# A change to a kernel

A Trainium2 kernel in raw Bass. Each change is traced through the code before it is run; then its result is given, and at the end why.

## The inputs

From the reference program:

~~~python
D_MODEL = 1024
BATCH = 1
SEQ = 2048
DEPTH = 1
PLE_DIM = 256
RWKV_HEADS = 8
RWKV_HEAD_DIM = 64
RWKV_WIDTH = RWKV_HEADS * RWKV_HEAD_DIM
DECAY_LORA = 64
AAA_LORA = 64
MV_LORA = 32
GATE_LORA = 128
LNX_EPS = 64e-5
SWA_Q_HEADS = 8
SWA_KV_HEADS = 2
SWA_HEAD_DIM = 64
SWA_GROUP = SWA_Q_HEADS // SWA_KV_HEADS
SWA_WIDTH = SWA_Q_HEADS * SWA_HEAD_DIM
SWA_KV_WIDTH = SWA_KV_HEADS * SWA_HEAD_DIM
WINDOW = 128
BLOCK = 128
ATTN_SCALE = 1.0 / math.sqrt(SWA_HEAD_DIM)
REL_BUCKETS = 32
REL_MAX_DIST = 128
MIX_WIDTH = RWKV_WIDTH + SWA_WIDTH
D_FF = 4 * D_MODEL
NORM_EPS = 1e-6
RWKV_COLS = 3 * RWKV_WIDTH + DECAY_LORA + AAA_LORA + GATE_LORA
SWA_COLS = SWA_WIDTH + 2 * SWA_KV_WIDTH
IN_COLS = RWKV_COLS + SWA_COLS
kernel_name = "hymba_rwkv7_swa_sink_hybrid"
_drawn_inputs = setup_inputs
def setup_inputs(seed: int = 0) -> dict:
    key = jax.random.key(seed)
    ks = iter(jax.random.split(key, 40))
    f32 = jnp.float32
    def nrm(shape, scale):
        return jax.random.normal(next(ks), shape, f32) * scale
    def gain(shape):
        return 1.0 + nrm(shape, 0.05)
    L, Lm1 = DEPTH, DEPTH - 1
    return {
        "x": nrm((BATCH, SEQ, D_MODEL), 1.0),
        "p": nrm((DEPTH, BATCH, SEQ, PLE_DIM), 1.0),
        "norm_mix_g": gain((L, D_MODEL)),
        "w_in": nrm((L, D_MODEL, IN_COLS), D_MODEL ** -0.5),
        "mu_shift": jax.random.uniform(next(ks), (L, RWKV_COLS), f32),
        "w0": jax.random.uniform(next(ks), (L, RWKV_WIDTH), f32, -5.0, 0.0),
        "w_up": nrm((L, DECAY_LORA, RWKV_WIDTH), 0.1),
        "a0": nrm((L, RWKV_WIDTH), 0.1),
        "a_up": nrm((L, AAA_LORA, RWKV_WIDTH), 0.5 * AAA_LORA ** -0.5),
        "g_up": nrm((L, GATE_LORA, RWKV_WIDTH), GATE_LORA ** -0.5),
        "vres_down": nrm((Lm1, D_MODEL, MV_LORA), D_MODEL ** -0.5),
        "mu_vres": jax.random.uniform(next(ks), (Lm1, MV_LORA), f32),
        "v0": 1.0 + nrm((Lm1, RWKV_WIDTH), 0.1),
        "vres_up": nrm((Lm1, MV_LORA, RWKV_WIDTH), 0.5 * MV_LORA ** -0.5),
        "k_k": 0.85 + nrm((L, RWKV_WIDTH), 0.05),
        "k_a": 1.0 + nrm((L, RWKV_WIDTH), 0.05),
        "r_k": nrm((L, RWKV_HEADS, RWKV_HEAD_DIM), 0.1),
        "lnx_g": gain((L, RWKV_WIDTH)),
        "lnx_b": nrm((L, RWKV_WIDTH), 0.01),
        "sinks": nrm((L, SWA_Q_HEADS), 1.0),
        "rel_bias": nrm((REL_BUCKETS, SWA_Q_HEADS), 0.5),
        "w_out": nrm((L, MIX_WIDTH, D_MODEL), MIX_WIDTH ** -0.5),
        "norm_mlp_g": gain((L, D_MODEL)),
        "w_ff_up": nrm((L, D_MODEL, D_FF), D_MODEL ** -0.5),
        "w_ff_down": nrm((L, D_FF, D_MODEL), D_FF ** -0.5),
        "ple_proj": nrm((L, PLE_DIM, D_MODEL), PLE_DIM ** -0.5),
        "ple_norm_g": gain((L, D_MODEL)),
        "ple_gate": nrm((L, D_MODEL, D_MODEL), D_MODEL ** -0.5),
        "final_norm_g": gain((D_MODEL,)),
    }
def setup_inputs(seed=0):
    import zlib
    import numpy as np
    out = dict(_drawn_inputs(seed))
    spreads = {}
    factors = {'w_up': 3.183,
     'a0': 3.799,
     'k_k': 14.715,
     'k_a': 2.73,
     'lnx_g': 3.455,
     'lnx_b': 30.276,
     'sinks': 8.0,
     'ple_norm_g': 3.36,
     'rel_bias': 3.228}
    for name, (base, spread) in spreads.items():
        noise = np.random.default_rng([zlib.crc32(name.encode()), seed]).standard_normal(out[name].shape)
        drawn = base * np.exp(spread * noise) if base else spread * noise
        out[name] = __import__('jax').numpy.asarray(drawn.astype(out[name].dtype))
    for name, factor in factors.items():
        out[name] = (out[name] * factor).astype(out[name].dtype)
    return out
~~~

## The kernel

This version passes the check below. Parts that the changes do not touch are left out, as marked.

~~~python
from contextlib import ExitStack
import numpy as np
import concourse.bass as bass
from concourse import mybir
F32 = mybir.dt.float32
F32R = mybir.dt.float32r
ALU = mybir.AluOpType
ACT = mybir.ActivationFunctionType
AX = mybir.AxisListType
P = 128
SEQ, D, PLE, FF = 2048, 1024, 256, 4096
DK = D // P
TILES = SEQ // P
HEADS, HD = 8, 64
RW = HEADS * HD
PAIRS = RW // P
# ... lines 17 to 29 left out
SUB = 32
LEVELS = 5
SEEN = P // SUB + 1
KEYS = SEEN * SUB
# ... lines 34 to 96 left out
NORM_DVE = [f"{s}{j}" for j in range(TPB) for s in ("inv", "xn")] + upto("lo", DK)
NORM_ACT = [f"{s}{j}" for j in range(TPB) for s in ("ss", "rms")] + upto("hi", DK)
PROJ_PE = upto("z", ZT)
PROJ_ACT = upto("copy", ZT)
PROJ_DVE = [f"{s}{f}" for f in range(RWT) for s in ("first", "diff", "zs", "keep")]
MIX_PE = (["lora", "gate", "norm", "beta", "alpha", "kappa"] + upto("score", 4) + ["bonus", "av", "att0", "mz0", "mz1", "att1",
           "mz2", "mz3", "mz4", "q", "b", "pv", "uw",
           "sa0", "grow0", "sa1", "grow1", "y", "out"])
MIX_ACT = ["tanh", "sig_g", "kk_sq", "sw", "av", "p_inc", "p_inv", "p_exc", "gate", "beta_t", "avt",
           "exp0", "esink0", "exp1", "esink1", "att", "y_rms"]
logits_of = lambda n: [f"{s}{n}" for s in ("logit", "max", "top", "neg", "gap")]
probs_of = lambda n: [f"{s}{n}" for s in ("den", "inv", "probs", "pt")]
level_of = lambda l: [f"{s}{l}" for s in ("z", "up", "m")]
MIX_DVE = (["kk_raw", "cum", "ascale", "kk_max", "kk_inv", "cumx", "kmod", "kka", "v_t", "alpha", "beta", "rk", "kappa", "ends", "rho", "alpha_t", "kappa_t"]
# ... lines 111 to 117 stand in the diff
        out += step(g, "up") + (tail if g == HG - 1 else []) + step(g, "down")
    return out
FIN_PE = (each("out", 2, 4) + upto("turn", DK)
          + per_group(lambda g, s: [f"up{g}_{i}" for i in range(8)] if s == "up" else [f"down{g}_{n}_{j}" for n in range(2) for j in range(4)],
                      ["pt"])
          + each("ple", 2, 4) + upto("xt", DK) + each("gate", 2, 4))
FIN_PE.insert(FIN_PE.index("up0_0") + 1, "inv_row")
for _turned, _last in (("turn0", "out1_3"), ("xt0", "ple1_3")):
    FIN_PE.remove(_turned)
    FIN_PE.insert(FIN_PE.index(_last), _turned)
FIN_ACT = (upto("ss0_", 4) + upto("ss1_", 3) + upto("hi", 4) + ["ss1_3"] + [f"hi{k}" for k in range(4, DK)] + ["rms", "inv_row"]
           + per_group(lambda g, s: [f"{s}{g}_{i}" for i in range(8) for s in ("square", "exact")] if s == "up" else [], upto("p_hi", 2))
           + each("e_copy", 2, 4)[:-1] + ["x2_hi0", "e_copy1_3"] + [f"x2_hi{k}" for k in range(1, DK)] + [f"{s}{j}" for s in ("ess", "erms") for j in range(4)]
           + each("sig", 2, 4))
FIN_DVE = (each("out_add", 2, 4) + upto("lo", 4) + ["ss"] + [f"lo{k}" for k in range(4, DK)] + ["inv"]
           + per_group(lambda g, s: [f"{s}{g}_{i}" for i in range(8) for s in ("relu", "h_lo")] if s == "up"
                       else [f"down_add{g}_{n}_{j}" for n in range(2) for j in range(4)], upto("p_lo", 2))
           + upto("x2_lo", DK) + [f"{s}{j}" for j in range(4) for s in ("einv", "e_norm")]
           + [f"{s}{n}_{j}" for n in range(2) for j in range(4) for s in ("gmul", "x_add")])
END_ACT = upto("sum0_", 4) + ["sum1_0", "rms0"] + [f"{s}{j - (s == 'left')}" for j in range(1, 4) for s in ("sum1_", "rms", "left")] + ["left3"]
END_DVE = upto("gained", 4) + ["rest"] + [f"{s}{j}" for j in range(4) for s in ("inv", "right")]
# ... lines 139 to 152 stand in the diff
    for i, place in enumerate(places):
        while given < place:
            next(fill)
            given += 1
        next(tiles[i // MIX_STEPS])
    for t in tiles:
        assert next(t, None) is None
    for _ in fill:
        pass
def one_after_another(*parts):
    for p in parts:
        yield from p
def whole_program(norm, proj, mix, fin):
    for part in (norm(0), proj(0)):
        for _ in part:
            pass
    side_by_side(one_after_another(proj(1), proj(2), proj(3)), [mix(t) for t in range(TPB)], BESIDE_PROJ)
    for b in range(1, BLOCKS):
        side_by_side(fin(b - 1), [mix(t) for t in range(b * TPB, (b + 1) * TPB)], BESIDE_FIN)
# ... lines 172 to 178 left out
def finish_layer(nc, x, p, mixT, out, params, consts, ple_g, final_g, w_out, w_up, w_down, w_ple, w_gate, first_block):
# ... lines 180 to 182 left out
    with ExitStack() as ctx:
        sb = lambda n, s, d=F32: ctx.enter_context(nc.sbuf_tensor(n, s, d))
        sem = lambda n: ctx.enter_context(nc.semaphore(n))
        ps = ctx.enter_context(nc.psum_tensor("ps", [P, 8, 512], F32))
# ... lines 187 to 207 left out
        v_raw, v_win = sb("v_raw", [P, P // SUB, KEYS]), sb("v_win", [P, SEEN, P])
# ... lines 209 to 215 left out
        pt = work[:, KK:T1 + 1, :].rearrange("p w t -> p (w t)")[:, 4 * KEYS:12 * KEYS].rearrange("p (kv j t) -> p kv j t", kv=2, j=PAIRS)
# ... lines 217 to 225 left out
        ysum, yvar = sb("ysum", [P, HEADS]), sb("yvar", [P, HEADS])
        xx = work[:, SW, :].rearrange("p (o q t) -> p o q t", o=2, q=HEADS)
        avt, xt64 = work[:, CUM, :], work[:, PINV, :].rearrange("p (q t) -> p q t", q=HEADS)
        wT = four(KK)
        sa, y, ysq = work[:, AV, :], work[:, KM, :], work[:, T1, :]
        attT = pp[:, 0, :, :]
        col = lambda n: par[:, PV[n][0]:PV[n][1]]
        cst = lambda n: con[:, CC[n][0]:CC[n][1]]
        ident = cst("ident")
        gain_of = (col("norm_mix_g"), col("norm_mlp_g"))
        over = lambda a, n: a.unsqueeze(2).broadcast_to([a.shape[0], a.shape[1], n])
        tok64 = lambda c: slice(c * CH, (c + 1) * CH)
        held64 = lambda c, a: tok64(c ^ a)
        four_tiles = [(f, a, c) for f in range(PAIRS) for a, c in ((0, 0), (1, 1), (1, 0), (0, 1))]
# ... lines 240 to 245 stand in the diff
        up_bank = lambda g, i: (i + 3) % 4 if g == 0 else i % 4
        last_up = lambda g, bank: 4 + (bank + 1) % 4 if g == 0 else 4 + bank
        ext, oneh = att_mem[0:HEADS, 0:EXT], att_mem[0:BUCKETS + 1, EXT:2 * EXT]
        relb = att_mem[0:BUCKETS + 1, 2 * EXT:2 * EXT + HEADS]
        par_in, con_in, ext_in, mix_in_c, gain_in = sem("par_in"), sem("con_in"), sem("ext_in"), sem("mix_consts_in"), sem("gain_in")
        ident_in, relb_one, ext_ps, ext_sb, row_st, skew_st, bias_in, set_up = (
            sem("ident_in"), sem("relb_one"), sem("ext_ps"), sem("ext_sb"), sem("row_st"), sem("skew_st"), sem("bias_in"), sem("set_up"))
        raw_in = [*raw_in_pair, sem("raw_in2"), sem("raw_in3")]
        w_hi_done, w_lo_done, w_used = sem("w_hi_done"), sem("w_lo_done"), sem("w_used")
        x_tile_in = [sem(f"x_tile_in{j}") for j in range(TPB)]
        z_stored = [sem("z_stored0"), sem("z_stored1")]
        v_in = sem("v_in")
        rw_in, qkv_in, rw_stored, att_stored = sem("rw_in"), sem("qkv_in"), sem("rw_stored"), sem("att_stored")
        x_in, p_in, h_in, out_stored = sem("x_in"), sem("p_in"), first_in, sem("out_stored")
        norm_pe, norm_act, norm_dve = Marks(sem("norm_pe"), NORM_PE), Marks(sem("norm_act"), NORM_ACT), Marks(sem("norm_dve"), NORM_DVE)
        proj_pe, proj_act, proj_dve = Marks(sem("proj_pe"), PROJ_PE), Marks(sem("proj_act"), PROJ_ACT), Marks(sem("proj_dve"), PROJ_DVE)
        mix_pe, mix_act, mix_dve = (Marks(sem("mix_pe"), MIX_PE), Marks(sem("mix_act"), MIX_ACT),
                                              Marks(sem("mix_dve"), MIX_DVE))
# ... lines 264 to 291 left out
        with nc.Block() as block:
            @block.sync
            def _(sp):
# ... lines 295 to 312 left out
                def load_qkv(t):
# ... lines 314 to 320 left out
                    for i in range(P // SUB):
                        m0 = 0 if t else P // SUB - i
                        cols = slice(t * P + (i + m0) * SUB, t * P + (i + SEEN) * SUB)
                        sp.dma_start(v_raw[sub32(i), :, m0 * SUB:], zT[ZT - 1, :, cols].rearrange("(b d) t -> d b t", d=SUB)).then_inc(qkv_in, 16)
# ... lines 325 to 328 left out
                def load_v(t):
                    stored_z(t)
                    for i in range(P // SUB):
                        cols = slice(PADC + t * P + i * SUB, PADC + t * P + (i + 1) * SUB)
                        sp.dma_start(kappa_t[sub32(i), :].rearrange("d (b t) -> d b t", t=SUB),
# ... lines 334 to 356 left out
                        yield
                        if b < BLOCKS - 1 and f in (10, 12, 14, 16):
                            yield
                    if b == 0:
                        sp.wait_ge(set_up, 7)
                        load_qkv(0)
                        load_rw(0)
                        load_v(0)
                def mix(t):
                    for step in range(MIX_STEPS):
                        if step == 13 and t < TILES - 1:
                            sp.wait_ge(*mix_pe.done(t, "att1"))
                            load_qkv(t + 1)
                        if step == 9 and t < TILES - 1:
# ... lines 371 to 383 stand in the diff
                def fin(b):
                    at = 0
                    def chunk():
                        nonlocal at
                        load_weights(fin_chunk(b, at) + 3)
                        at += 1
                    for i in range(8):
                        chunk()
                        yield
                        if i == 0:
                            if b:
                                sp.wait_ge(*fin_dve.done(b - 1, "x_add1_3"))
                            else:
                                sp.wait_ge(*norm_dve.done(BLOCKS - 1, "xn3"))
# ... lines 398 to 450 left out
            def _(pe):
                T = nc.tensor
# ... lines 453 to 459 left out
                def norm_round(b, r):
# ... lines 461 to 465 left out
                    for k in (2 * r, 2 * r + 1):
                        for j in range(TPB):
                            mm = T.transpose(ps[:, norm_bank(b, k), j * P:(j + 1) * P], e[:, j, k * P:(k + 1) * P], ident)
                    mm.then_inc(norm_pe.mark(f"turn{r}"), 1)
                def norm(b):
                    pe.wait_ge(ident_in, 16)
                    for j in range(TPB):
                        pe.wait_ge(*norm_dve.done(b, f"xn{j}"))
                        for k in range(DK):
                            mm = T.transpose(ps[:, norm_bank(b, k), j * P:(j + 1) * P], e[:, j, k * P:(k + 1) * P], ident)
# ... lines 476 to 478 left out
                def proj(b):
                    hi, lo = hT[b % 2]
                    for f in range(ZT):
# ... lines 482 to 486 left out
                        if b == 0 and f == 1:
                            pe.wait_ge(ext_in, 32)
                            pe.wait_ge(relb_one, 1)
                            T.matmul(ps[0:HEADS, M0, 0:EXT], relb, oneh, start=True, stop=True).then_inc(ext_ps, 1)
                        dst = ps[:, f % 2, :]
                        for k in range(DK):
# ... lines 493 to 495 left out
                            mm = T.matmul(dst, wh, hi[:, k, :], start=(k == 0), stop=False)
                            if k == 0:
                                mm.then_inc(w_used, 1)
                            T.matmul(dst, wh, lo[:, k, :], start=False, stop=False)
                            mm = T.matmul(dst, wl, hi[:, k, :], start=False, stop=(k == DK - 1))
# ... lines 501 to 505 left out
                            norm_round(b + 1, f // 2 - 5)
                            yield
                def mix(t):
                    after = lambda marks, step: pe.wait_ge(*marks.done(t, step))
                    pair = lambda h: (h % 2, h // 2)
                    quad = lambda f, a: a * PAIRS + f
                    def scores(r):
                        for j in (2 * r, 2 * r + 1):
                            for i in range(P // SUB):
                                for kv in range(2):
                                    rows = half64(kv)
                                    mm = T.matmul(ps[sub32(i), M1 + kv, (j % 2) * KEYS:(j % 2 + 1) * KEYS], qT[rows, j, sub32(i)],
                                                  kT[rows, i * SUB:i * SUB + KEYS], start=True, stop=True)
                        mm.then_inc(mix_pe.mark(f"att{r}"), 1)
                    def probs_by_values():
# ... lines 521 to 527 stand in the diff
                        for f in range(PAIRS):
                            mm = T.transpose(ps[:, bank, f * P:(f + 1) * P], src[:, f, :], ident)
                        mm.then_inc(mix_pe.mark(name), 1)
                    if t:
                        pe.wait_ge(*mix_dve.done(t - 1, "rw"))
                    else:
                        pe.wait_ge(ext_sb, 1)
                    yield
                    after(mix_act, "sig_g")
                    for f in range(PAIRS):
                        T.matmul(ps[:, M3, f * P:(f + 1) * P], lora[0:HD, f * P:(f + 1) * P], zs[0:HD, 12, :], start=True, stop=True)
                        mm = T.matmul(ps[:, M0, f * P:(f + 1) * P], lora[HD:P, f * P:(f + 1) * P], zs[HD:P, 12, :], start=True, stop=True)
                    mm.then_inc(mix_pe.mark("lora"), 1)
                    for f in range(PAIRS):
                        mm = T.matmul(ps[:, M1, f * P:(f + 1) * P], gup[:, f * P:(f + 1) * P], zs[:, 13, :], start=True, stop=True)
                    mm.then_inc(mix_pe.mark("gate"), 1)
                    after(mix_act, "kk_sq")
                    for f in range(PAIRS):
                        mm = T.matmul(ps[:, M2, 2 * f:2 * f + 2], four(T1)[:, f, :], ones[:, 0:P:HD], start=True, stop=True)
# ... lines 547 to 551 left out
                    after(mix_act, "gate")
# ... lines 553 to 561 left out
                    after(mix_act, "beta_t")
                    after(mix_dve, "alpha_t")
                    after(mix_dve, "kappa_t")
                    for g in range(2):
                        for f in (2 * g, 2 * g + 1):
                            for src, at in ((four(AV), 0), (four(KM), 2 * CH)):
                                for a in range(2):
                                    for c in range(2):
                                        at_f = (f % 2) * 4 * CH + at
                                        mm = T.matmul(ps[tok64(c), M0 + 2 * g + a, at_f:at_f + 2 * CH], src[half64(a), f, tok64(c)],
                                                      pp[half64(a), :, f, tok64(c)], start=True, stop=True)
# ... lines 573 to 579 left out
                    for n in range(2):
                        for a in range(2):
                            mm = T.matmul(ps[half64(a ^ n), M3 if n else M0, PAIRS * HD:], ones[half64(a), half64(a)],
                                          work[half64(a), KK, n * PAIRS * HD:(n + 1) * PAIRS * HD], start=True, stop=True)
                    mm.then_inc(mix_pe.mark("bonus"), 1)
                    for f, a, c in four_tiles:
                        h = 2 * f + a
                        mm = T.matmul(ps[held64(c, a), M3 if a else M0, f * HD:(f + 1) * HD], bm[tok64(c), h, 2, :],
# ... lines 588 to 592 left out
                    for l in range(LEVELS):
                        after(mix_dve, f"m{l}" if l else "yb")
                        for q in range(HEADS):
                            for i in range(4):
                                mm = T.matmul(ps[sub32(i), M0, (l % 2) * 256 + q * SUB:(l % 2) * 256 + (q + 1) * SUB], ax[sub32(i), q, :],
                                              xx[sub32(i), 1, q, :], start=True, stop=True)
# ... lines 599 to 604 left out
                    for h in range(HEADS):
                        a, f = pair(h)
                        q = quad(f, a)
                        for c in range(2):
                            mm = T.matmul(ps[sub32(2 * c + 1), M0, q * SUB:(q + 1) * SUB], bm[sub32(2 * c), h, 0, SUB:], xx[sub32(2 * c), 0, q, :],
                                          start=True, stop=True)
                    mm.then_inc(mix_pe.mark("q"), 1)
                    yield
                    after(mix_dve, "q")
                    for q in range(HEADS):
                        for c in range(2):
                            mm = T.matmul(ps[sub32(2 * c), M0, 256 + q * SUB:256 + (q + 1) * SUB], ax[sub32(2 * c + 1), q, :], xx[sub32(2 * c + 1), 1, q, :],
                                          start=True, stop=True)
                    mm.then_inc(mix_pe.mark("b"), 1)
                    yield
# ... lines 620 to 628 stand in the diff
                            T.matmul(ps[half64(a), M0 + c, f * CH:(f + 1) * CH], alpha_t[tok64(c), h * HD:(h + 1) * HD],
                                     xt64[tok64(c), quad(f, a), :], start=True, stop=True)
                    for f, a, c in four_tiles:
                        h = 2 * f + a
                        mm = T.matmul(ps[held64(c, a), M2 + a, f * HD:(f + 1) * HD], xt64[tok64(c), quad(f, a), :],
                                      avt[tok64(c), h * HD:(h + 1) * HD], start=(f == 0), stop=False)
                    mm.then_inc(mix_pe.mark("uw"), 1)
                    yield
                    def state_grow(c):
                        for h in range(HEADS):
                            a, f = pair(h)
                            dst = ps[half64(a), M0 + c, f * HD:(f + 1) * HD]
# ... lines 641 to 647 stand in the diff
                    for h in range(HEADS):
                        a, f = pair(h)
                        mm = T.matmul(ps[held64(0, a), M2 + a, f * HD:(f + 1) * HD], wT[half64(a), f, tok64(0)], state[half64(a), 0, f, :],
                                      start=False, stop=(f == PAIRS - 1))
                    mm.then_inc(mix_pe.mark("sa0"), 1)
                    for h in range(HEADS):
                        a, f = pair(h)
                        for c in range(2):
                            T.matmul(ps[half64(a), M0 + c, f * HD:(f + 1) * HD], kappa_t[tok64(c), h * HD:(h + 1) * HD],
                                     v_t[tok64(c), h * HD:(h + 1) * HD], start=(f == 0), stop=False)
                    yield
                    after(mix_dve, "sa0")
                    state_grow(0)
                    yield
                    def into_y(f, a, c, stationary, moving, start, stop):
                        return T.matmul(ps[held64(c, a), M2 + a, (PAIRS + f) * HD:(PAIRS + f + 1) * HD], stationary, moving, start=start, stop=stop)
                    after(mix_dve, "state0")
                    for h in range(HEADS):
                        a, f = pair(h)
                        T.matmul(ps[held64(1, a), M2 + a, f * HD:(f + 1) * HD], wT[half64(a), f, tok64(1)], state[half64(a), 1, f, :],
                                 start=False, stop=(f == PAIRS - 1))
                    for f in range(PAIRS):
                        for a, c in ((0, 0), (1, 1), (0, 1), (1, 0)):
                            mm = into_y(f, a, c, pp[half64(a), 1, f, tok64(c)], state[half64(a), c, f, :], f == 0, False)
                    mm.then_inc(mix_pe.mark("sa1"), 1)
                    yield
                    after(mix_dve, "sa1")
                    state_grow(1)
                    pe.wait_ge(*mix_pe.done(t, "sa1"))
                    for rows_of, src in ((3, v_t), (1, sa)):
                        for f, a, c in four_tiles:
                            h = 2 * f + a
                            mm = into_y(f, a, c, bm[tok64(c), h, rows_of, :], src[tok64(c), h * HD:(h + 1) * HD], False, rows_of == 1 and f == PAIRS - 1)
                    mm.then_inc(mix_pe.mark("y"), 1)
# ... lines 682 to 685 left out
                    for f in range(PAIRS):
                        mm = T.transpose(ps[:, M0, f * P:(f + 1) * P], y[:, f * P:(f + 1) * P], ident)
# ... lines 688 to 690 left out
                def fin(b):
# ... lines 692 to 697 left out
                    def by_tokens(s, hi, lo, k0, j, first, final, name, opens):
                        for k in range(2):
                            ah, al = (a[:, k0 + k, j * P:(j + 1) * P] for a in (hi, lo))
                            wh, wl = (w[:, s, k * 512:(k + 1) * 512] for w in (w_hi, w_lo))
                            mm = T.matmul(ps[:, j, :], ah, wh, start=(first and k == 0), stop=False)
                            if opens and k == 0:
                                mm.then_inc(w_used, 1)
                            T.matmul(ps[:, j, :], ah, wl, start=False, stop=False)
                            mm = T.matmul(ps[:, j, :], al, wh, start=False, stop=(final and k == 1))
                        if final:
                            mm.then_inc(fin_pe.mark(name), 1)
                    def turn(name, low, k):
                        if k >= 4:
                            done(fin_dve, f"{low}{(0, 1, 2, 4)[k - 4]}")
                        for j in range(4):
                            mm = T.transpose(ps[:, turn_bank(k), j * P:(j + 1) * P], xr[:, j, k * P:(k + 1) * P], ident)
# ... lines 714 to 734 left out
                    def up_half(s, g, i, half):
                        bank = up_bank(g, i)
                        for k in range(4 * half, 4 * half + 4):
# ... lines 738 to 740 left out
                            mm = T.matmul(ps[:, bank, :], wh, act_hi[:, k, :], start=(k == 0), stop=False)
                            if k == 0:
                                mm.then_inc(w_used, 1)
                            T.matmul(ps[:, bank, :], wh, act_lo[:, k, :], start=False, stop=False)
                            mm = T.matmul(ps[:, bank, :], wl, act_hi[:, k, :], start=False, stop=(k == DK - 1))
# ... lines 746 to 761 left out
                    for g in range(HG):
                        for i in range(8):
# ... lines 764 to 774 left out
                            if g == 0 and i == 0:
                                done(fin_dve, "inv")
                                for j in range(4):
                                    mm = T.transpose(ps[:, 2, j * P:(j + 1) * P], stat[:, 1, j:j + 1].broadcast_to([P, P]), ident)
                                mm.then_inc(fin_pe.mark("inv_row"), 1)
                            yield
                        if g == HG - 1:
# ... lines 782 to 784 left out
                            for k in range(2):
                                for j in range(4):
                                    mm = T.transpose(ps[:, k, j * P:(j + 1) * P], pin[:, j, k * P:(k + 1) * P], ident)
# ... lines 788 to 845 left out
            def _(act):
# ... lines 847 to 883 left out
                def bias_rows(f):
                    if f == 1:
                        act.wait_ge(ext_ps, 1)
                        S.activation(ext, ps[0:HEADS, M0, 0:EXT], ACT.Copy).then_inc(ext_sb, 1)
# ... lines 888 to 893 left out
                    if f == 12:
                        act.wait_ge(skew_st, 16)
                        for i in range(P // SUB):
                            act.dma_start(bias[sub32(i), :, :], bass.AP(skew, P - 1, [[EXT - 1, SUB], [P * EXT, HEADS], [1, KEYS]])).then_inc(bias_in, 16)
# ... lines 898 to 926 left out
                def mix(t):
# ... lines 928 to 931 left out
                    def exps(r):
# ... lines 933 to 935 left out
                        o.then_inc(mix_act.mark(f"exp{r}"), 1)
                        S.activation(esink[:, :], gap[:, :], ACT.Exp).then_inc(mix_act.mark(f"esink{r}"), 1)
                    def copy(step, dst, src, made):
                        after(mix_pe, made)
                        S.activation(dst, src, ACT.Copy).then_inc(mix_act.mark(step), 1)
                    for step in range(MIX_STEPS):
                        if step == 0:
                            act.wait_ge(rw_in, 16 * (t + 1))
                            S.activation(zs[0:HD, 12, :], zs[0:HD, 12, :], ACT.Tanh).then_inc(mix_act.mark("tanh"), 1)
                            S.activation(zs[:, 13, :], zs[:, 13, :], ACT.Sigmoid).then_inc(mix_act.mark("sig_g"), 1)
                            after(mix_dve, "kk_raw")
                            S.activation(work[:, T1, :], work[:, KK, :], ACT.Square).then_inc(mix_act.mark("kk_sq"), 1)
                        if step == 1:
                            after(mix_pe, "lora")
                            for name, dst, bank, base in (("sw", SW, M3, "w0"), ("av", AV, M0, "a0")):
                                for f in range(PAIRS):
                                    o = S.activation(four(dst)[:, f, :], ps[:, bank, f * P:(f + 1) * P], ACT.Sigmoid, bias=col(base)[:, f:f + 1])
                                o.then_inc(mix_act.mark(name), 1)
                        if step == 3:
                            after(mix_dve, "cum")
                            S.activation(pp[:, 1, :, :], four(CUM), ACT.Exp, scale=-DECAY).then_inc(mix_act.mark("p_inc"), 1)
                            S.activation(four(PINV), four(CUM), ACT.Exp, scale=DECAY).then_inc(mix_act.mark("p_inv"), 1)
                            after(mix_dve, "cumx")
                            if t:
                                act.wait_ge(att_stored, 16 * t)
                            S.activation(pp[:, 0, :, :], four(SW), ACT.Exp, scale=-DECAY).then_inc(mix_act.mark("p_exc"), 1)
                            if t:
                                act.wait_ge(*mix_dve.done(t - 1, "rw_gate"))
                            copy("gate", gate[:, :, :], ps[:, M1, :].rearrange("p (f t) -> p f t", f=PAIRS), "gate")
                        if step == 5:
                            copy("beta_t", beta_t[:, :], ps[:, M1, :], "beta")
                        if step == 8:
                            after(mix_pe, "av")
                            of_head = avt.rearrange("p (f a v) -> p a f v", a=2, v=HD)
                            S.activation(of_head[:, 0], ps[:, M0, 0:PAIRS * HD].rearrange("p (f v) -> p f v", f=PAIRS), ACT.Copy)
                            for c in range(2):
                                o = S.activation(of_head[tok64(c), 1], ps[held64(c, 1), M3, 0:PAIRS * HD].rearrange("p (f v) -> p f v", f=PAIRS), ACT.Copy)
                            o.then_inc(mix_act.mark("avt"), 1)
# ... lines 974 to 982 stand in the diff
                def fin(b):
                    done = lambda marks, step: act.wait_ge(*marks.done(b, step))
                    at = 0
                    def chunk(freed=None):
                        nonlocal at
                        high(fin_chunk(b, at) + 1, freed)
                        at += 1
                    def sums(n, j):
                        done(fin_dve, f"out_add{n}_{j}")
                        if n or j:
                            done(fin_act, f"ss{(4 * n + j - 1) // 4}_{(j - 1) % 4}")
                        S.activation(tmp[:, 0, :], xr[:, j, n * 512:(n + 1) * 512], ACT.Square, accum_out=stat[:, 4 + n, j:j + 1]).then_inc(
                            fin_act.mark(f"ss{n}_{j}"), 1)
                    for i in range(8):
# ... lines 997 to 1135 left out
            def _(dve):
# ... lines 1137 to 1152 left out
                def split_mix(b, c):
                    dve.wait_ge(*h_act.done(b, f"hi{c}"))
                    part = slice(2 * c, 2 * c + 2)
# ... lines 1156 to 1197 left out
                def mix(t):
# ... lines 1199 to 1206 left out
                    def logits(n):
                        after(mix_pe, f"att{n}")
                        for kv in range(2):
                            hs = slice(4 * kv + 2 * n, 4 * kv + 2 * n + 2)
                            o = V.scalar_tensor_tensor(logit[:, 2 * kv:2 * kv + 2, :].rearrange("p h t -> p (h t)"), ps[:, M1 + kv, 0:2 * KEYS], HD ** -0.5,
                                                       bias[:, hs, :].rearrange("p h t -> p (h t)"), ALU.mult, ALU.add)
                        if t == 0:
                            o.then_inc(set_up, 1)
                            dve.wait_ge(set_up, 8 + n)
                            for i in range(P // SUB):
                                before = logit[sub32(i), :, 0:P - i * SUB]
# ... lines 1218 to 1222 left out
                        of_round = sink[:, :].rearrange("p (kv r j) -> p kv r j", kv=2, r=2)[:, :, n, :]
                        two = lambda a: a[:, :].rearrange("p (kv j) -> p kv j", kv=2)
# ... lines 1225 to 1228 left out
                    def probabilities(n):
                        after(mix_act, f"esink{n}")
# ... lines 1231 to 1236 left out
                        V.transpose(pt[:, :, 2 * n:2 * n + 2, :].rearrange("p kv j t -> p kv (j t)"), logit.rearrange("p (kv j) t -> p kv (j t)", kv=2)).then_inc(mix_dve.mark(f"pt{n}"), 1)
                    def chunk_of_sa(c):
                        after(mix_pe, f"sa{c}")
                        for a in range(2):
                            key = over(knorm[tok64(c), :].rearrange("p (f a) -> p a f", a=2)[:, a], HD)
                            o = V.tensor_tensor(sa[tok64(c), :].rearrange("p (f a v) -> p a f v", a=2, v=HD)[:, a],
                                                ps[held64(c, a), M2 + a, 0:PAIRS * HD].rearrange("p (f v) -> p f v", f=PAIRS), key, ALU.mult)
                        o.then_inc(mix_dve.mark(f"sa{c}"), 1)
                    def chunk_of_state(c):
                        after(mix_pe, f"grow{c}")
                        V.tensor_tensor(grow, ps[:, M0 + c, 0:PAIRS * HD].rearrange("p (f v) -> p f v", f=PAIRS), state[:, c, :, :],
                                        ALU.add).then_inc(mix_dve.mark(f"grow{c}"), 1)
                        own(f"grow{c}")
                        V.tensor_tensor(state[:, 1 - c, :, :], grow, ends[:, :, c:c + 1].broadcast_to([P, PAIRS, HD]), ALU.mult).then_inc(
                            mix_dve.mark(f"state{c}"), 1)
# ... lines 1252 to 1254 left out
                    for step in range(MIX_STEPS):
# ... lines 1256 to 1258 left out
                        if step == 2:
                            after(mix_act, "sw")
# ... lines 1261 to 1263 left out
                            after(mix_act, "av")
# ... lines 1265 to 1282 left out
                        if step == 4:
                            after(mix_act, "p_exc")
# ... lines 1285 to 1304 left out
                        if step == 7:
                            for n in range(4):
                                after(mix_pe, f"score{n}")
                                h0 = 4 * (n // 2) + n % 2
                                V.tensor_tensor(bm[:, h0:h0 + 3:2, :, :].rearrange("p h a t -> p h (a t)"),
                                                ps[:, M0 + n, :].rearrange("p (h x) -> p h x", h=2),
                                                cst("score_mask").unsqueeze(1).broadcast_to([P, 2, 4 * CH]), ALU.mult).then_inc(mix_dve.mark(f"mask{n}"), 1)
                        if step == 8:
                            own("mask3")
                            own("kk_inv")
                            for i in range(4):
                                at = (i % 2) * SUB
                                o = V.tensor_tensor(xx[sub32(i), 1, :, :].rearrange("p (a f) t -> p f a t", a=2),
                                                    bm[sub32(i), :, 0, at:at + SUB].rearrange("p (f a) t -> p f a t", a=2),
                                                    over(knorm[sub32(i), :], SUB).rearrange("p (f a) t -> p f a t", a=2), ALU.mult)
                            o.then_inc(mix_dve.mark("init"), 1)
                        if 8 <= step < 8 + LEVELS:
                            l = step - 8
                            if l:
                                after(mix_pe, f"mz{l - 1}")
                                V.tensor_tensor(xx[:, 1, :, :], ps[:, M0, ((l - 1) % 2) * 256:((l - 1) % 2) * 256 + 256].rearrange("p (q t) -> p q t", q=HEADS), xx[:, 1, :, :],
# ... lines 1326 to 1332 left out
                        if step == 8:
                            after(mix_pe, "bonus")
                            after(mix_act, "avt")
                            if t:
                                dve.wait_ge(*mix_dve.done(t - 1, "rw_gate"))
                            bonus = lambda rows, n: ps[rows, M3 if n else M0, PAIRS * HD:].rearrange("p (f t) -> p f t", t=P)
                            V.tensor_tensor(yb[:, 0:2, :], bonus(slice(0, P), 0), v[:, 0:2, :], ALU.mult)
                            for a in range(2):
                                o = V.tensor_tensor(yb[half64(a), 2:4, :], bonus(half64(1 - a), 1), v[half64(a), 2:4, :], ALU.mult)
# ... lines 1342 to 1345 left out
                        if step == 9:
                            dve.wait_ge(qkv_in, 16 * (2 + P // SUB) * (t + 1))
                            if t:
                                dve.wait_ge(*mix_pe.done(t - 1, "pv"))
                            V.transpose(v_win[:, :, :].rearrange("p m (b d) -> p m b d", d=SUB), v_raw[:, :, :].rearrange("p b (m t) -> p m b t", t=SUB)).then_inc(
# ... lines 1351 to 1356 left out
                        if step == 8 + LEVELS:
                            after(mix_pe, f"mz{LEVELS - 1}")
                            V.tensor_tensor(xx[:, 1, :, :], ps[:, M0, 0:256].rearrange("p (q t) -> p q t", q=HEADS), xx[:, 1, :, :],
# ... lines 1360 to 1368 left out
                                            cst("half_sel").rearrange("p (h t) -> p h t", h=2).unsqueeze(1).broadcast_to([P, HEADS, 2, SUB]),
                                            ALU.mult).then_inc(mix_dve.mark("xt64"), 1)
                        if step == 14:
                            after(mix_pe, "q")
                            for c in range(2):
                                rows = sub32(2 * c + 1)
                                o = V.tensor_copy(ax[rows, :, :], ps[rows, M0, 0:256].rearrange("p (q t) -> p q t", q=HEADS))
                            o.then_inc(mix_dve.mark("q"), 1)
                        if step == 14:
                            probabilities(1)
                        if step == 15:
                            after(mix_pe, "b")
                            own("xt64")
                            for c in range(2):
# ... lines 1383 to 1399 stand in the diff
                            V.tensor_scalar(ysum[:, :], ysum[:, :], 1.0 / HD, None, ALU.mult).then_inc(mix_dve.mark("y_mean"), 1)
                            own("y_mean")
                            of_head = lambda rows, a: (ps[rows, M2 + a, PAIRS * HD:].rearrange("p (f v) -> p f v", f=PAIRS),
                                                       over(ysum[rows, :].rearrange("p (f a) -> p a f", a=2)[:, a], HD))
                            y_head = y.rearrange("p (f a v) -> p a f v", a=2, v=HD)
                            V.tensor_tensor(y_head[:, 0], *of_head(slice(0, P), 0), ALU.subtract)
                            for c in range(2):
                                o = V.tensor_tensor(y_head[tok64(c), 1], *of_head(held64(c, 1), 1), ALU.subtract)
                            o.then_inc(mix_dve.mark("y"), 1)
# ... lines 1409 to 1423 stand in the diff
                                o = V.tensor_scalar(rw[:, f, :], ps[:, M0, f * P:(f + 1) * P], ln[:, 0, f:f + 1], ln[:, 1, f:f + 1], ALU.mult, ALU.add)
                            o.then_inc(mix_dve.mark("rw"), 1)
                            own("rw")
                            V.tensor_tensor(rw[:, :, :], rw[:, :, :], yb[:, :, :], ALU.add).then_inc(mix_dve.mark("rw_yb"), 1)
                            own("rw_yb")
                            after(mix_act, "gate")
                            V.tensor_tensor(rw[:, :, :], rw[:, :, :], gate[:, :, :], ALU.mult).then_inc(mix_dve.mark("rw_gate"), 1)
                        yield
                def fin(b):
                    done = lambda marks, step: dve.wait_ge(*marks.done(b, step))
                    half = lambda n: slice(n * 512, (n + 1) * 512)
                    at = 0
                    def chunk():
                        nonlocal at
# ... lines 1438 to 1555 left out
def pack(inputs):
    f = lambda n: np.ascontiguousarray(inputs[n])
    per_feature = lambda a: np.asarray(a).reshape(-1, P).T
# ... lines 1559 to 1605 left out
~~~

## The check

Each version is built for the chip and then run in the instruction-level simulator with its race detector on. The run must end, and the outputs must be finite and agree with the reference within bounds. A version can fail by a data race, a semaphore race, a deadlock, NaN or inf, wrong values, a read of memory that it has not written, or a refusal by the build. The simulator fills memory that was never written with NaN and refuses most reads of bytes that still belong to an earlier tile. The race detector takes semaphore waits and drains, with what follows from them, as order. Queue order serves between TensorE's matmuls and transposes, except in the row-tile case below; on another engine it does not order a compute instruction's write after an earlier compute instruction's read, whatever the distance. It also counts as data races, when nothing orders them, two engines on one PSUM bank and 32-partition quadrant, reads included; two matmuls from different row tiles of one tiling mode into one bank and quadrant; and two Pool instructions in which different Q7 cores both read or both write the same 16 partitions, the cores being counted from each operand's start partition. A wait on an engine's compute instruction covers its earlier compute instructions. Most reads of SBUF or PSUM bytes last written under another tensor's name are refused, padding included.

## Change 1, to the kernel above

~~~diff
--- before.py
+++ after.py
@@ -111,7 +111,7 @@
            + upto("mask", 4) + ["init", "up0", "m0", "yb", "corner"] + logits_of(0) + level_of(1) + ["v_turn"] + level_of(2) + probs_of(0) + level_of(3) + logits_of(1)
            + level_of(4) + [f"z{LEVELS}", "inv_t", "inv", "xt64", "q"] + probs_of(1)
            + ["b", "wT", "sa0", "grow0", "state0", "sa1", "y_sum", "y_mean", "y", "y_sq", "grow1", "state1", "y_var", "y_inv", "y_norm", "rw", "rw_yb", "rw_gate"])
-MIX_STEPS = 26
+MIX_STEPS = 25
 def per_group(step, tail):
     out = []
     for g in range(HG):
@@ -139,14 +139,14 @@
 LAST_ACT = upto("fss", 4) + upto("frms", 4)
 LAST_DVE = [f"{s}{j}" for j in range(4) for s in ("finv", "fout")]
 FIN_CHUNKS = 8 + HG * 16 + 2 + 8
-BESIDE_PROJ = (4, 6, 6, 9, 9, 11, 13, 14, 15, 17, 19, 21, 22, 24, 25, 26, 27, 28, 30, 31, 32, 34, 35, 35, 37, 39, 39, 40, 40, 41, 42,
-               43, 44, 44, 45, 46, 47, 48, 49, 51, 52, 53, 54, 55, 56, 57, 58, 59, 61, 61, 63, 65, 65, 66, 66, 68, 68, 72, 72, 74,
-               75, 77, 78, 79, 80, 81, 82, 83, 84, 84, 85, 85, 86, 87, 88, 88, 90, 91, 91, 92, 92, 93, 95, 97, 97, 98, 99, 101, 103,
-               104, 105, 107, 108, 109, 110, 110, 111, 111, 112, 113, 115, 117, 118, 119)
-BESIDE_FIN = (0, 2, 2, 3, 3, 6, 6, 8, 11, 13, 19, 23, 25, 27, 29, 30, 32, 33, 34, 35, 36, 37, 39, 39, 41, 41, 42, 42, 42, 46, 46,
-               47, 47, 48, 49, 50, 52, 53, 55, 57, 59, 60, 62, 63, 64, 65, 66, 67, 69, 70, 71, 71, 72, 73, 73, 73, 78, 78, 78, 79,
-               80, 82, 84, 85, 87, 89, 91, 93, 95, 96, 97, 98, 100, 101, 104, 104, 105, 105, 106, 106, 106, 110, 110, 111, 112, 112,
-               113, 115, 116, 119, 121, 123, 127, 129, 132, 133, 134, 137, 138, 143, 146, 148, 149, 154)
+BESIDE_PROJ = (4, 6, 6, 9, 9, 11, 13, 14, 15, 17, 19, 21, 22, 24, 25, 26, 27, 30, 31, 32, 34, 35, 35, 37, 39, 39, 40, 40, 41, 42,
+               43, 44, 44, 45, 46, 47, 48, 49, 51, 52, 53, 54, 56, 57, 58, 59, 61, 61, 63, 65, 65, 66, 66, 68, 68, 72, 72, 74,
+               75, 77, 78, 79, 80, 81, 82, 83, 84, 85, 85, 86, 87, 88, 88, 90, 91, 91, 92, 92, 93, 95, 97, 97, 98, 99, 101, 103,
+               104, 105, 107, 108, 109, 110, 111, 111, 112, 113, 115, 117, 118, 119)
+BESIDE_FIN = (0, 2, 2, 3, 3, 6, 6, 8, 11, 13, 19, 23, 25, 27, 29, 30, 32, 34, 35, 36, 37, 39, 39, 41, 41, 42, 42, 42, 46, 46, 47,
+              47, 48, 49, 50, 52, 53, 55, 57, 59, 60, 62, 64, 65, 66, 67, 69, 70, 71, 71, 72, 73, 73, 73, 78, 78, 78, 79, 80, 82,
+              84, 85, 87, 89, 91, 93, 95, 97, 98, 100, 101, 104, 104, 105, 105, 106, 106, 106, 110, 110, 111, 112, 112, 113, 115,
+              116, 119, 121, 123, 127, 129, 132, 134, 137, 138, 143, 146, 148, 149, 154)
 def side_by_side(fill, tiles, places):
     assert len(places) == MIX_STEPS * len(tiles)
     given = 0
@@ -240,6 +240,7 @@
         half64 = lambda a: slice(a * HD, (a + 1) * HD)
         sub32 = lambda i: slice(i * SUB, (i + 1) * SUB)
         M0, M1, M2, M3 = 4, 5, 6, 7
+        AT_PV = slice(3 * P, 4 * P)
         hT = ((h_hi, h_lo), (act_hi, act_lo))
         norm_bank = lambda b, k: 2 + k % 2 if b else k
         turn_bank = lambda k: (0, 1, 2, 3, 0, 1, 2, 0)[k]
@@ -371,13 +372,13 @@
                             sp.wait_ge(*mix_pe.done(t, "gate"))
                             sp.wait_ge(*mix_dve.done(t, "yb"))
                             load_rw(t + 1)
-                        if step == 18:
+                        if step == 17:
                             sp.wait_ge(*mix_act.done(t, "att"))
                             sp.dma_start(mixT[PAIRS:, :, t * P:(t + 1) * P].rearrange("f p t -> p f t"), attT).then_inc(att_stored, 16)
-                        if step == 22 and t < TILES - 1:
+                        if step == 21 and t < TILES - 1:
                             sp.wait_ge(*mix_pe.done(t, "grow1"))
                             load_v(t + 1)
-                        if step == 25:
+                        if step == 24:
                             sp.wait_ge(*mix_dve.done(t, "rw_gate"))
                             sp.dma_start(mixT[0:PAIRS, :, t * P:(t + 1) * P].rearrange("f p t -> p f t"), rw[:, :, :]).then_inc(rw_stored, 16)
                         yield
@@ -521,7 +522,7 @@
                         for m in range(SEEN):
                             for i in range(P // SUB):
                                 for kv in range(2):
-                                    mm = T.matmul(ps[half64(kv), M0 + i, 0:P], v_win[sub32(i), m, half64(kv)],
+                                    mm = T.matmul(ps[half64(kv), M0 + i, AT_PV], v_win[sub32(i), m, half64(kv)],
                                                   pt[sub32(i), kv, :, m * SUB:(m + 1) * SUB], start=(m == 0), stop=(m == SEEN - 1))
                         mm.then_inc(mix_pe.mark("pv"), 1)
                     def tokens_major(name, bank, src):
@@ -620,9 +621,7 @@
                     after(mix_dve, "b")
                     after(mix_dve, "pt1")
                     probs_by_values()
-                    yield
                     after(mix_dve, "xt64")
-                    after(mix_act, "att")
                     for h in range(HEADS):
                         a, f = pair(h)
                         for c in range(2):
@@ -641,7 +640,7 @@
                             mm = T.matmul(dst, beta_t[tok64(c), h * HD:(h + 1) * HD], sa[tok64(c), h * HD:(h + 1) * HD],
                                           start=False, stop=(f == PAIRS - 1))
                         mm.then_inc(mix_pe.mark(f"grow{c}"), 1)
-                    after(mix_dve, "wT")
+                    after(mix_act, "att")
                     pe.wait_ge(set_up, 7)
                     if t:
                         pe.wait_ge(*mix_dve.done(t - 1, "state1"))
@@ -974,9 +973,10 @@
                         if step in (9, 12):
                             exps(step // 12)
                         if step == 16:
+                            after(mix_dve, "wT")
                             copy("att", attT.rearrange("p j (i t) -> p i j t", i=P // SUB),
-                                 ps[:, M0:M0 + P // SUB, 0:P].rearrange("p i (j t) -> p i j t", j=PAIRS), "pv")
-                        if step == 22:
+                                 ps[:, M0:M0 + P // SUB, AT_PV].rearrange("p i (j t) -> p i j t", j=PAIRS), "pv")
+                        if step == 21:
                             after(mix_dve, "y_var")
                             S.activation(yvar[:, :], yvar[:, :], ACT.Sqrt, scale=1.0 / HD, bias=lnx_eps[:, 0:1]).then_inc(mix_act.mark("y_rms"), 1)
                         yield
@@ -1383,17 +1383,17 @@
                                 rows = sub32(2 * c)
                                 o = V.tensor_copy(xt64[rows, :, SUB:], ps[rows, M0, 256:512].rearrange("p (q t) -> p q t", q=HEADS))
                             o.then_inc(mix_dve.mark("b"), 1)
-                        if step == 17:
+                        if step == 16:
                             after(mix_pe, "uw")
                             V.tensor_copy(wT.rearrange("p f (c t) -> p c f t", c=2),
                                           ps[:, M0:M0 + 2, 0:256].rearrange("p c (f t) -> p c f t", f=PAIRS)).then_inc(mix_dve.mark("wT"), 1)
+                        if step == 17:
+                            chunk_of_sa(0)
                         if step == 18:
-                            chunk_of_sa(0)
+                            chunk_of_state(0)
                         if step == 19:
-                            chunk_of_state(0)
+                            chunk_of_sa(1)
                         if step == 20:
-                            chunk_of_sa(1)
-                        if step == 21:
                             after(mix_pe, "y")
                             V.tensor_reduce(ysum[:, :].rearrange("p (f a) -> p f a", a=2), y_ps, AX.X, ALU.add).then_inc(mix_dve.mark("y_sum"), 1)
                             own("y_sum")
@@ -1409,15 +1409,15 @@
                             own("y")
                             V.tensor_tensor(ysq, y, y, ALU.mult).then_inc(mix_dve.mark("y_sq"), 1)
                             chunk_of_state(1)
-                        if step == 22:
+                        if step == 21:
                             own("y_sq")
                             V.tensor_reduce(yvar[:, :], ysq.rearrange("p (h v) -> p h v", h=HEADS), AX.X, ALU.add).then_inc(mix_dve.mark("y_var"), 1)
-                        if step == 23:
+                        if step == 22:
                             after(mix_act, "y_rms")
                             V.reciprocal(yvar[:, :], yvar[:, :]).then_inc(mix_dve.mark("y_inv"), 1)
                             own("y_inv")
                             V.tensor_tensor(y3, y3, over(yvar[:, :], HD), ALU.mult).then_inc(mix_dve.mark("y_norm"), 1)
-                        if step == 24:
+                        if step == 23:
                             after(mix_pe, "out")
                             dve.wait_ge(rw_stored, 16 * t) if t else None
                             for f in range(PAIRS):
~~~

### Trace

1. The hunks in order.
 - `MIX_STEPS` goes 26 to 25.
 - `BESIDE_PROJ` and `BESIDE_FIN` are shortened.
 - `AT_PV = slice(3 * P, 4 * P)` is added, PSUM columns 384:512.
 - SP: the att store moves 18 to 17, `load_v(t + 1)` 22 to 21, the rw store 25 to 24.
 - PE: `probs_by_values` writes `M0 + i` at `AT_PV`.
 - PE: the `yield` and `after(mix_act, "att")` before uw go.
 - PE: `after(mix_dve, "wT")` before sa0 becomes `after(mix_act, "att")`.
 - ACT: the att copy first waits for wT and reads `AT_PV`; y_rms moves to 21.
 - DVE: wT and everything after it move one step earlier.

2. List lengths. `side_by_side` asserts `len(places) == MIX_STEPS * len(tiles)`, which is 25 * 4 = 100. `BESIDE_PROJ` rows hold 30 + 28 + 28 + 14 = 100. `BESIDE_FIN` rows hold 31 + 29 + 25 + 15 = 100. Both match and neither decreases anywhere.

3. Generator lengths. SP, ACT and DVE loop over `range(MIX_STEPS)`, so each yields 25 times. PE loses exactly one yield, and the passing version needed 26, so it yields 25. `assert next(t, None) is None` holds.

4. Does the renumbering drop or reorder a step? The DVE marks run b (15), wT (16), sa0 (17), grow0/state0 (18), sa1 (19), y_sum to state1 (20), y_var (21), y_inv/y_norm (22), rw (23). That is the tail of `MIX_DVE` unchanged. Step 16 had no printed DVE branch before, and the `if` blocks stand in ascending order. The ACT tail stays att, y_rms. The PE mark order pv, uw, sa0, grow0, sa1, grow1, y is unchanged.

5. Is there a cycle among the new waits? PE emits pv and uw with waits on b, pt1 and xt64 only. DVE wT waits for uw. ACT att waits for wT and pv. PE sa0 waits for att. The chain is uw, wT, att, sa0, and none of the first three waits for sa0. SP at 17 waits for att, made at 16; SP at 21 waits for grow1, made in PE's segment that feeds DVE step 20. y_rms at 21 waits for y_var, issued by DVE at 21 without needing y_rms; y_inv at 22 needs y_rms. All engines share one place list, so the fill chunks keep the same relative order. No cycle.

6. Can pv at 384:512 overwrite live PSUM data?
 - M0: "b" writes 256:512, and DVE copies it out under mark b. PE has `after(mix_dve, "b")` before pv.
 - M1, M2: logits occupy 0:2*KEYS = 0:320, read by DVE before pt1, which PE waits for.
 - M3: the bonus at 256:512 is read for yb, an earlier DVE mark than b; avt's ACT read of M3 was waited for by DVE at step 8, before b.

 The new columns are free in all four banks.

7. Do pv and uw collide on columns? uw writes `M0 + c` at `f * CH`, 0:256, and `M2 + a` at `f * HD`, 0:256. pv ends in 384:512, so they are disjoint. uw's starts clear written-bits for the whole bank, pv's columns included. The Trainium skill, on PSUM, says first_mm clears bits over a bank × quadrants and leaves data it does not write readable. pv's last accumulation (`m == SEEN - 1` = 4) is issued before uw, and matmuls complete in program order, so no later pv matmul needs those bits. In the opposite direction, pv's `start=(m == 0)` comes before any uw group opens. No value is lost.

8. Row tiles. No wait now stands between pv and uw. pv has K = 32 rows `sub32(i)`, M = 64 columns; uw has K = 64 rows `tok64(c)`, M = 64. In M1, pv comes from rows 32:64 (i = 1) and uw from rows 64:128 (c = 1), into the same quadrants. Is this the row-tile race? The check counts different row tiles of one tiling mode; a 32-row tile and a 64-row tile are two modes. The Trainium skill's PSUM page likewise reports the error for row tiles of one tiling mode, and does not say that a change of mode collides. The byte ranges are disjoint too. Within pv, row tile i goes to its own bank `M0 + i`. Within uw, M0 and M1 each see one row tile c, and in `M2 + a` the row tile c goes to `held64(c, a)`, separate quadrants. This stays the most exposed place, though the stated rule does not reach it.

9. The removed wT wait. sa0 takes rows `half64(a)` into `held64(0, a)` of `M2 + a`. For a = 1 that is row tile 64:128, where uw used 0:64 in the same mode. A completed-uw wait is required here. PE's att wait provides it: att follows ACT's wT wait, which follows DVE's uw wait. The same chain orders PE's read of `wT` after DVE's write. Closed by `after(mix_act, "att")`.

10. Bank conflicts during the att copy. ACT reads banks 4 to 7 over all quadrants.
 - PE: uw is complete (through wT), and sa0, the kappa matmuls and `into_y` all sit below the att wait. `into_y` writes 256:512 of M2 and M3, overlapping `AT_PV`, but after att.
 - DVE: its wT read of M0:M0+2 is complete before ACT starts; its next reads, `chunk_of_sa(0)`, wait for sa0 and hence att.
 - The printed fills use banks 0 to 3, among them proj `f % 2`, norm `2 + k % 2` beside the mix, fin `j`, `up_bank` and `turn_bank`. The ext matmul into M0 precedes ext_sb, which PE waits for at t = 0.

 Between pv and the copy, DVE reads M0 and M1 for wT only after uw, so no PE write overlaps it.

11. SBUF lifetimes. wT covers 512 elements from KK; pt starts at 4 * KEYS = 640, so they do not overlap. The start of that region probably holds the logits (its declaration is left out), last read by DVE for pt1; PE waits for pt1 before uw, which DVE waits for before wT, so that write-after-read is ordered. sa, y and ysq are written after sa0, by which time pv is complete. uw reads xt64 and avt: xt64's last writer is b, waited for; avt was waited for by DVE before b. attT is `pp[:, 0]`, read by the score matmuls long before pv; the later write is safe. The next tile's p_exc still waits for `att_stored`, and v_win still waits for pv.

12. Operand legality. The new slice is 128 fp32 columns inside a 512-column bank. The ACT source `ps[:, M0:M0+4, AT_PV]` rearranges 128 into j = 4 by 32, matching attT's `p i j t`. The output was fp32 SBUF before and still is. ACT reads while the `M2 + a` group is open, uw having `stop=False`, but it reads only `AT_PV`, 384:512, outside uw's 0:256, and pv's own group there ended with `stop=(m == SEEN - 1)`; the PSUM page says that hardware allows a synchronised read during a group.

13. Tile boundary. PE for t + 1 waits for rw of t, which follows y, sa0 and att, so pv's banks are free. At the last tile (t = 15) the SP conditions `t < TILES - 1` still skip the loads, and both stores are still issued at 17 and 24.

14. Weighing. No fault was found. The riskiest new access is uw following pv into banks M0 to M3 with no wait: disjoint columns, different tiling modes and program order close it. The ACT read of banks 4 to 7 is closed by the wT wait on one side and PE's att wait on the other. The version is forecast to pass, with the remaining doubt on the row-tile treatment across modes and on the left-out lines.

Verdict before the run: it passes the check (chance of passing: 85 in 100).

### Result

The version passed the check. It also gave the right result on a Trainium2 chip.

## Why change 1 passed

A near version failed with a data race:

~~~text
PsumBankConflict: PSUM bank conflict (core 0): Activation READ(ps) and the earlier PE WRITE(ps) both use PSUM bank 4, partitions 0-31, and nothing orders them: the earlier instruction is PE instruction #1218 and engine Activation is only synchronized with PE instructions through #1209.
Prior Instruction I-3010 :  PE Matmult out=[dt.float32@ps_set+2176:[[4096, 64], [1, 64]]] in=[dt.float32@work_set+1152:[[3584, 64], [1, 64]], dt.float32@alpha_t_set+256:[[512, 64], [1, 64]]] start_tensor_calc=True stop_tensor_calc=True tile_size=(64, 64) tile_position=(0, 0) 
[cut]
~~~

From that version to this one:

~~~diff
--- before.py
+++ after.py
@@ -641,5 +641,5 @@
                                           start=False, stop=(f == PAIRS - 1))
                         mm.then_inc(mix_pe.mark(f"grow{c}"), 1)
-                    after(mix_dve, "wT")
+                    after(mix_act, "att")
                     pe.wait_ge(set_up, 7)
                     if t:
@@ -662,5 +662,4 @@
                         return T.matmul(ps[held64(c, a), M2 + a, (PAIRS + f) * HD:(PAIRS + f + 1) * HD], stationary, moving, start=start, stop=stop)
                     after(mix_dve, "state0")
-                    after(mix_act, "att")
                     for h in range(HEADS):
                         a, f = pair(h)
@@ -975,4 +974,5 @@
                             exps(step // 12)
                         if step == 16:
+                            after(mix_dve, "wT")
                             copy("att", attT.rearrange("p j (i t) -> p i j t", i=P // SUB),
                                  ps[:, M0:M0 + P // SUB, AT_PV].rearrange("p i (j t) -> p i j t", j=PAIRS), "pv")
~~~

The easiest place to break is the att copy. ACT reads `ps[:, M0:M0 + P // SUB, AT_PV]`, banks 4 to 7, while PE now goes from `pv` into the `uw` matmuls with only `after(mix_dve, "xt64")` between them, a wait that the earlier wait for b already covers. Disjoint columns do not help: the stated check counts two engines on one bank and quadrant, and the Trainium skill's PSUM page says such a collision is by bank and quadrant, not address.

ACT's `after(mix_dve, "wT")` closes this. DVE makes `wT` only after `after(mix_pe, "uw")`, so every `uw` write is complete before the read. On the other side PE's `after(mix_act, "att")` holds sa0, the kappa matmuls and `state_grow(0)` until the read is over. It also carries the old `wT` wait, through ACT.

The near version had no `wT` wait on ACT. Its copy knew PE only through #1209; #1218 is an `alpha_t` write into bank 4. Offset 2176 = 4 * 512 + 128 gives f = 2, h = 4, c = 0, the ninth `uw` matmul, so #1209 is the last `pv` matmul. The message names the pair; the identification comes from the code.

That version also waited for att only after `state0`. With the ACT wait alone, sa0 and the kappa writes would still be unordered with the copy (not run).

The trace in hindsight. The forecast was right. Step 10 decided it, with step 5 for the absence of a cycle and step 9 for the wait that att carries. One statement is false as written: step 8's "No wait now stands between pv and uw", repeated in step 14. `after(mix_dve, "xt64")` still stands there, as step 5 had noted. DVE marks xt64 before b, so that wait adds no order and the conclusions stand. Step 11 guessed where the logits lie, their declaration being left out; step 10's claim that the fills stay in banks 0 to 3 covers printed fills only. The simulator pass settles step 8's doubt for the checker: `pv` in 32-row tiles followed by `uw` in 64-row tiles in one bank is not reported. The chip result shows only that its run came out right, not that a mode change is safe in general.

To carry over. When a wait between two matmul groups is removed and another engine still reads the first group's banks, check that the reader waits for the second group's writes too, and that the next writes to those banks wait for the reader, even where the columns are disjoint.
